# A change to a kernel

A Trainium2 kernel in Tile. Each change is traced through the code before it is run; then its result is given, and at the end why.

## The inputs

From the reference program:

~~~python
D_MODEL = 1024
BATCH = 1
SEQ = 1024
DEPTH = 1
SSM_HEADS = 16
SSM_HEAD_DIM = 64
SSM_WIDTH = SSM_HEADS * SSM_HEAD_DIM
SSM_GROUPS = 2
SSM_STATE = 128
CONV_WIDTH = 4
CHUNK = 128
CONV_DIM = SSM_WIDTH + 2 * SSM_GROUPS * SSM_STATE
ATT_HEADS = 16
ATT_HEAD_DIM = 64
ATT_WIDTH = ATT_HEADS * ATT_HEAD_DIM
Q_BLOCK = 128
MIX_WIDTH = SSM_WIDTH + ATT_WIDTH
D_FF = 4 * D_MODEL
SPLITS = [SSM_WIDTH,
          SSM_WIDTH + CONV_DIM,
          SSM_WIDTH + CONV_DIM + SSM_HEADS,
          SSM_WIDTH + CONV_DIM + SSM_HEADS + ATT_WIDTH,
          SSM_WIDTH + CONV_DIM + SSM_HEADS + 2 * ATT_WIDTH,
          SSM_WIDTH + CONV_DIM + SSM_HEADS + 3 * ATT_WIDTH]
IN_COLS = SPLITS[-1] + ATT_HEADS
DEEPNORM_ALPHA = (2.0 * DEPTH) ** 0.25
DEEPNORM_BETA = (8.0 * DEPTH) ** -0.25
LN_EPS = 1e-5
RMS_EPS = 1e-5
kernel_name = "hymba_ssd_fox_deepnorm_adaln"
_drawn_inputs = setup_inputs
def setup_inputs(seed: int = 0) -> dict:
    key = jax.random.key(seed)
    ks = jax.random.split(key, 24)
    f32 = jnp.float32
    nrm = lambda k, shape, s: jax.random.normal(k, shape, f32) * s
    dt0 = jnp.exp(jax.random.uniform(ks[6], (DEPTH, SSM_HEADS), f32,
                                     np.log(1e-3).astype(np.float32), np.log(1e-1).astype(np.float32)))
    return {
        "x": nrm(ks[0], (BATCH, SEQ, D_MODEL), 1.0),
        "c": nrm(ks[1], (BATCH, D_MODEL), 1.0),
        "w_ada": nrm(ks[2], (DEPTH, D_MODEL, 6 * D_MODEL), 0.5 * D_MODEL ** -0.5),
        "b_ada": nrm(ks[3], (DEPTH, 6 * D_MODEL), 0.01),
        "w_in": nrm(ks[4], (DEPTH, D_MODEL, IN_COLS), D_MODEL ** -0.5),
        "conv_w": nrm(ks[5], (DEPTH, CONV_WIDTH, CONV_DIM), CONV_WIDTH ** -0.5),
        "conv_b": nrm(ks[7], (DEPTH, CONV_DIM), 0.01),
        "dt_bias": dt0 + jnp.log(-jnp.expm1(-dt0)),
        "a_log": jnp.log(jax.random.uniform(ks[8], (DEPTH, SSM_HEADS), f32, 1.0, 16.0)),
        "d_skip": 1.0 + nrm(ks[9], (DEPTH, SSM_HEADS), 0.1),
        "ssm_norm_w": 1.0 + nrm(ks[10], (DEPTH, SSM_WIDTH), 0.05),
        "f_bias": jax.random.uniform(ks[11], (DEPTH, ATT_HEADS), f32, 1.0, 4.0),
        "attn_norm_w": 1.0 + nrm(ks[12], (DEPTH, ATT_WIDTH), 0.05),
        "w_out": nrm(ks[13], (DEPTH, MIX_WIDTH, D_MODEL), DEEPNORM_BETA * MIX_WIDTH ** -0.5),
        "ln1_g": 1.0 + nrm(ks[14], (DEPTH, D_MODEL), 0.05),
        "ln1_b": nrm(ks[15], (DEPTH, D_MODEL), 0.01),
        "w_ff_in": nrm(ks[16], (DEPTH, D_MODEL, D_FF), D_MODEL ** -0.5),
        "w_ff_out": nrm(ks[17], (DEPTH, D_FF, D_MODEL), DEEPNORM_BETA * D_FF ** -0.5),
        "ln2_g": 1.0 + nrm(ks[18], (DEPTH, D_MODEL), 0.05),
        "ln2_b": nrm(ks[19], (DEPTH, D_MODEL), 0.01),
    }
def setup_inputs(seed=0):
    import zlib
    import numpy as np
    out = dict(_drawn_inputs(seed))
    spreads = {}
    factors = {'b_ada': 3.593,
     'conv_b': 8.0,
     'ssm_norm_w': 3.402,
     'attn_norm_w': 3.369,
     'ln1_b': 5.587,
     'ln2_b': 5.694}
    for name, (base, spread) in spreads.items():
        noise = np.random.default_rng([zlib.crc32(name.encode()), seed]).standard_normal(out[name].shape)
        drawn = base * np.exp(spread * noise) if base else spread * noise
        out[name] = __import__('jax').numpy.asarray(drawn.astype(out[name].dtype))
    for name, factor in factors.items():
        out[name] = (out[name] * factor).astype(out[name].dtype)
    return out
~~~

## The kernel

This version passes the check below. Parts that the changes do not touch are left out, as marked.

~~~python
from contextlib import ExitStack, contextmanager
import concourse.bass as bass
import concourse.tile as tile
from concourse import mybir
from concourse.masks import make_identity
from concourse._compat import with_exitstack
F32 = mybir.dt.float32
F32R = mybir.dt.float32r
BF16 = mybir.dt.bfloat16
AF = mybir.ActivationFunctionType
ALU = mybir.AluOpType
PSUM = bass.MemoryType.PSUM
DRAM = bass.MemoryType.DRAM
P = 128
D = 1024
T = 1024
KT = D // P
TB = T // P
NH = 16
NPAIR = 8
NF = 32
ALPHA = 2.0 ** 0.25
LN_EPS = 1e-5
RMS_EPS = 1e-5
NEG = -1.0e30
TAPS = None
@with_exitstack
def layer_kernel(ctx, tc, x, xT, cols, rows3, w_ada, b_ada, w_in, w_dtf, w_out, ln_rows, w1, w2, out):
    nc = tc.nc
    def tap(name, t):
        if TAPS is not None and name in TAPS:
            shape = list(t.shape)
            o = nc.dram_tensor(f"tap_{name}", shape, F32, kind="ExternalOutput").ap()
            nc.sync.dma_start(out=o, in_=t)
    cst = ctx.enter_context(tc.tile_pool(name="cst", bufs=1))
    sb = ctx.enter_context(tc.tile_pool(name="sb", bufs=1))
    sm = ctx.enter_context(tc.tile_pool(name="sm", bufs=4))
    ps = ctx.enter_context(tc.tile_pool(name="ps", bufs=1, space=PSUM))
    dr = ctx.enter_context(tc.tile_pool(name="dr", bufs=1, space=DRAM))
    SLOTS = {"hx": 8, "qk": 8, "v": 4, "w": 3, "raw": 2, "P": 5, "pt": 4, "cum": 2, "misc": 3, "ex": 2}
    def T4(tag, name, dt=F32, shape=(P, 1024)):
        return sb.tile(list(shape), dt, name=name, tag=tag, bufs=SLOTS[tag])
    def R4(tag, name, shape=(P, 1024)):
        return T4(tag, name, F32R, shape)
    PB = {"mm": 1, "S": 2, "t": 2, "o": 1}
    def PT(tag, name, shape=(P, 512), dt=F32):
        return ps.tile(list(shape), dt, name=name, tag=tag, bufs=PB[tag])
    def mm(o, l, r, start, stop):
        nc.tensor.matmul(o, l, r, start=start, stop=stop)
    def load(o, i):
        return nc.sync.dma_start(out=o, in_=i)
    store = load
    @contextmanager
    def after(ins):
        with tc.issue_after(ins.ins):
            yield
    def split(raw, hi, lo, hi_eng="pool", scale=None, lo_eng="dve"):
        if scale is None:
            if hi_eng == "pool":
                nc.gpsimd.tensor_scalar(hi, raw, 1.0, 1.0, op0=ALU.mult, op1=ALU.mult)
            elif hi_eng == "act":
                nc.scalar.copy(hi, raw)
            else:
                nc.vector.tensor_copy(hi, raw)
            eng = nc.vector if lo_eng == "dve" else nc.gpsimd
            eng.tensor_tensor(lo, raw, hi.bitcast(F32), op=ALU.subtract)
        else:
            nc.scalar.activation(hi, raw, AF.Copy, scale=scale)
            nc.vector.scalar_tensor_tensor(lo, raw, scale, hi.bitcast(F32), op0=ALU.mult, op1=ALU.subtract)
    identf = cst.tile([P, P], F32, name="identf")
    make_identity(nc, identf)
    identb = cst.tile([P, P], BF16, name="identb")
    nc.vector.tensor_copy(identb, identf)
    ones = cst.tile([P, P], F32, name="ones")
    nc.vector.memset(ones, 1.0)
    tri = cst.tile([P, P], F32, name="tri")
    nc.gpsimd.affine_select(tri, ones, pattern=[[1, P]], compare_op=ALU.is_ge, fill=0.0, base=0,
                            channel_multiplier=-1)
    maskf = cst.tile([P, P], F32, name="maskf")
    nc.vector.memset(maskf, 0.0)
    nc.gpsimd.affine_select(maskf, maskf, pattern=[[-1, P]], compare_op=ALU.is_ge, fill=NEG, base=0,
                            channel_multiplier=1)
    maskb = cst.tile([P, P], BF16, name="maskb")
    nc.vector.tensor_copy(maskb, maskf)
    mhalf = cst.tile([P, 8], F32, name="mhalf")
    nc.vector.memset(mhalf, -0.5)
    sgn = cst.tile([P, 32], F32, name="sgn")
    nc.vector.memset(sgn[:, :16], 1.0)
    nc.vector.memset(sgn[:, 16:], -1.0)
    col = cst.tile([P, 156], F32, name="col")
    load(col, cols)
    b_t = col[:, 8:56]
    cw = col[:, 56:104].rearrange("p (a b) -> p a b", b=4)
    cb_ = col[:, 104:116]
    dsk = col[:, 116:124]
    nw = col[:, 124:140]
    l1t = col[:, 140:156]
    c_act = cst.tile([P, KT], F32, name="c_act")
    nc.scalar.activation(c_act, col[:, 0:8], AF.Silu)
    SH1, SC1, G1, SH2, SC2, G2 = range(6)
    mod_t = cst.tile([P, 6, KT], F32, name="mod_t")
    def ada_sum(sec, j, tag, name):
        raw = T4(tag, "raw_ada", shape=(P, KT, P))
        load(raw, w_ada[sec * 8 + j])
        nc.gpsimd.tensor_tensor(raw, raw, c_act.unsqueeze(2).broadcast_to([P, KT, P]), op=ALU.mult)
        red = sb.tile([P, P], F32, name="ada_red", tag="q2", bufs=4)
        nc.vector.tensor_reduce(red, raw.rearrange("p k c -> p c k"), axis=mybir.AxisListType.X, op=ALU.add)
        return red
    hT = []
    marks = {}
    ADA_TAGS = ["P"] * 5 + ["pt"] * 4 + ["cum"] * 2 + ["P"] * 5
    HI_DVE = 5
    PE_ADA = 2
    def h_tile(j):
        pst = PT("t", "ada_ps", (P, 2))
        for i, sec in enumerate((SC1, SH1)):
            if j < PE_ADA:
                raw = T4(ADA_TAGS[2 * j + i], "raw_ada", shape=(P, KT, P))
                load(raw, w_ada[sec * 8 + j])
                for k in range(KT):
                    mm(pst[:, i:i + 1], raw[:, k, :], c_act[:, k:k + 1], k == 0, k == KT - 1)
            else:
                mm(pst[:, i:i + 1], ada_sum(sec, j, ADA_TAGS[2 * j + i], "r"), ones[:, 0:1], True, True)
        nc.vector.scalar_tensor_tensor(mod_t[:, SC1, j:j + 1], pst[:, 0:1], 1.0, b_t[:, 8 + j:9 + j],
                                       op0=ALU.add, op1=ALU.add)
        nc.vector.tensor_tensor(mod_t[:, SH1, j:j + 1], pst[:, 1:2], b_t[:, j:j + 1], op=ALU.add)
        xt = T4("v", "xt")
        marks["xt"] = load(xt, xT[j * P:(j + 1) * P, :])
        nc.scalar.activation(xt, xt, AF.Identity, scale=mod_t[:, SC1, j:j + 1], bias=mod_t[:, SH1, j:j + 1])
        t = sb.tile([P, 2, T], F32R, name="h_hl", tag="hx", bufs=SLOTS["hx"])
        split(xt, t[:, 0, :], t[:, 1, :], "dve" if j >= HI_DVE else "act")
        hT.append((t[:, 0, :], t[:, 1, :]))
    NP = NF // 2
    NS = NP - 2
    ND = NS // 2
    w2r = w2.rearrange("(n i p) d -> p i n d", i=2, p=P)
    w2t = [dr.tile([4, P, 2, 512], F32, name=f"w2t{i}") for i in range(ND)]
    w2_left = list(range(NS))
    def w2_sums():
        if not w2_left:
            return
        n = w2_left.pop(0)
        t = T4("ex", "w2_b", shape=(P, 2, 2, 512))
        load(t, w2r[:, :, n, :].rearrange("p i (h c) -> p i h c", h=2))
        b11, b12, b21, b22 = t[:, 0, 0], t[:, 0, 1], t[:, 1, 0], t[:, 1, 1]
        for o, x_, y_ in ((b11, b12, b11), (b12, b22, b12), (b22, b22, b11), (b21, b21, b22)):
            nc.gpsimd.tensor_tensor(o, x_, y_, op=ALU.subtract)
        store(w2t[n // 2][:, :, n % 2, :].rearrange("o p c -> p o c"), t.rearrange("p i h c -> p (i h) c"))
    g_rows = {}
    gsum = {}
    def ada_rest(sec, j):
        red = ada_sum(sec, j, "raw", "r")
        yield
        pst = PT("mm", "adar_ps", (P, P))
        if sec in (G1, G2):
            mm(pst, ones, red, True, True)
            if j == 0:
                gsum[sec] = dr.tile([P, 1024], F32, name=f"grow{sec}")
            g = sb.tile([P, P], F32, name="ada_g", tag="q2", bufs=4)
            nc.vector.tensor_copy(g, pst)
            load(gsum[sec][:, j * P:(j + 1) * P], g)
        else:
            mm(pst[:, 0:1], red, ones[:, 0:1], True, True)
            nc.vector.tensor_tensor(mod_t[:, sec, j:j + 1], pst[:, 0:1], b_t[:, sec * 8 + j:sec * 8 + j + 1], op=ALU.add)
    rest = [(s, j) for s in (SC2, SH2, G2, G1) for j in range(8)]
    pend = []
    def ada_some(n):
        for g in pend:
            next(g, None)
        pend.clear()
        for _ in range(min(n, len(rest))):
            g = ada_rest(*rest.pop(0))
            next(g)
            pend.append(g)
    def w_prep(src, hi_eng="pool", tag="w"):
        raw = T4("raw", "raw_w", shape=(P, KT, P))
        ld = load(raw, src)
        w = []
        for kh in range(2):
            t = R4(tag, "w_hl", (P, 2, 4, P))
            split(raw[:, kh * 4:kh * 4 + 4, :], t[:, 0], t[:, 1], hi_eng)
            w.append(t)
        return w, ld
    def wk_(w, k):
        return w[k // 4][:, 0, k % 4, :], w[k // 4][:, 1, k % 4, :]
    def proj(w, half, M=P, o=None, tag="mm", ks=range(KT)):
        if o is None:
            o = PT(tag, "mm_ps")
        ts = slice(half * 512, half * 512 + 512)
        for k in ks:
            whi, wlo = wk_(w, k)
            mm(o[:M], whi, hT[k][0][:, ts], k == 0, False)
            mm(o[:M], whi, hT[k][1][:, ts], False, False)
            mm(o[:M], wlo, hT[k][0][:, ts], False, k == KT - 1)
        return o
    h_tile(0)
    dtf_w = T4("misc", "dtf_w", shape=(P, KT, 32))
    load(dtf_w, w_dtf)
    dtf_t = R4("misc", "dtf_hl", (P, 2, KT, 32))
    split(dtf_w, dtf_t[:, 0], dtf_t[:, 1], "dve")
    ZI, XI, QI, KI, VI = 0, 8, 20, 28, 36
    w_first = [w_prep(w_in[XI + 8], "dve")[0]]
    for j in range(1, KT):
        h_tile(j)
    row3 = cst.tile([P, 48], F32, name="row3")
    load(row3, rows3.partition_broadcast(P))
    dtfb = row3[:, 0:32]
    alog = row3[:, 32:48]
    dtf_raw = T4("misc", "dtf_raw")
    for half in range(2):
        o = proj([dtf_t[:, :, 0:4, :], dtf_t[:, :, 4:8, :]], half, 32, tag=("mm", "o")[half])
# ... lines 212 to 215 left out
    dtn = cst.tile([P, 8, 32], F32, name="dtn")
    nc.vector.tensor_tensor(dtn, tp, dtfb.unsqueeze(1).broadcast_to([P, 8, 32]), op=ALU.add)
    nc.vector.tensor_tensor(dtn, dtn, sgn.unsqueeze(1).broadcast_to([P, 8, 32]), op=ALU.mult)
    wk = T4("misc", "wk", shape=(P, 4, 256))
    u, s_, s2, q_ = (wk[:, i, :] for i in range(4))
    av = dtn.rearrange("p a b -> p (a b)")
    nc.vector.scalar_tensor_tensor(u, av, -1.0, av, op0=ALU.mult, op1=ALU.min)
    nc.scalar.activation(u, u, AF.Exp)
    nc.vector.tensor_scalar(s_, u, 2.0, None, op0=ALU.add)
    nc.vector.reciprocal(s_, s_)
# ... lines 226 to 233 left out
    an = cst.tile([P, 16], F32, name="an")
    nc.scalar.activation(an, alog, AF.Exp)
    al = T4("misc", "al", shape=(P, 8, 32))
    nc.vector.tensor_scalar(an, an, -1.0, None, op0=ALU.mult)
    nc.vector.tensor_tensor(al[:, :, :16], dtn[:, :, :16], an.unsqueeze(1).broadcast_to([P, 8, 16]), op=ALU.mult)
    nc.vector.tensor_copy(al[:, :, 16:], dtn[:, :, 16:])
    cst_ps = PT("t", "cs_ps", (P, 2, 8, 32))
    csp, ttp = cst_ps[:, 0], cst_ps[:, 1]
    for o, w in ((csp, tri), (ttp, ones)):
        mm(o.rearrange("p a b -> p (a b)"), w, al.rearrange("p a b -> p (a b)"), True, True)
    cs = cst.tile([P, 8, 32], F32, name="cs")
    tot = cst.tile([P, 8, 32], F32, name="tot")
    nc.vector.tensor_copy(tot, ttp)
    nc.vector.tensor_copy(cs, csp)
    dte = cst.tile([P, 8, 16], F32, name="dte")
    nc.vector.tensor_tensor(dte, tot[:, :, :16], cs[:, :, :16], op=ALU.subtract)
    nc.scalar.activation(dte, dte, AF.Exp)
    etot = cst.tile([P, 8, 16], F32, name="etot")
    nc.scalar.activation(etot, tot[:, :, :16], AF.Exp)
    rowd = dr.tile([32, T], F32, name="rowd")
    def row_form(first):
        rows = T4("misc", "rows")
        for hb in range(2):
            rp = PT("t", "r_ps")
            for b in range(4):
                nc.tensor.transpose(rp[:16, b * P:(b + 1) * P], cs[:, hb * 4 + b, first:first + 16], identf)
            nc.vector.tensor_copy(rows[:16, hb * 512:hb * 512 + 512], rp[:16])
        load(rowd[first:first + 16, :], rows[:16])
    row_form(0)
    def forget_rows():
        off = cst.tile([P, 8, 16], F32, name="off")
        nc.vector.tensor_copy(off[:, 0, :], tot[:, 0, 16:])
        for b in range(1, 7):
            nc.vector.tensor_tensor(off[:, b, :], off[:, b - 1, :], tot[:, b, 16:], op=ALU.add)
        nc.vector.tensor_tensor(cs[:, 1:, 16:], cs[:, 1:, 16:], off[:, 0:7, :], op=ALU.add)
        row_form(16)
    def conv_tile(i, utag, atag, w=None, pst=None):
# ... lines 271 to 278 left out
        for half in range(2):
            hs = slice(half * 512, half * 512 + 512)
            o = pst[:, hs] if pst is not None else proj(w, half, tag=("mm", "o")[half])
            nc.scalar.copy(u[:, hs], o)
            nc.scalar.activation(a[:, hs], o, AF.Identity, bias=cb_[:, i:i + 1], scale=cw[:, i, 3:4])
        for tapi in (2, 1, 0):
            s = 3 - tapi
            nc.vector.scalar_tensor_tensor(a[:, s:], u[:, :T - s], cw[:, i, tapi:tapi + 1], a[:, s:],
                                           op0=ALU.mult, op1=ALU.add)
        nc.scalar.activation(a, a, AF.Silu)
        return a
    def z_tile(i):
        w, _ = w_prep(w_in[ZI + i])
        z = T4("qk", "z_s")
        for half in range(2):
            o = proj(w, half, tag="t")
            nc.scalar.activation(z[:, half * 512:half * 512 + 512], o, AF.Silu)
        return z
    persist = ["P", "P", "P", "P", "P", "pt"]
    CT, BN, CBM = [], [], []
    def group_prep(g):
        wb = w_first[0] if g == 0 else None
        bT = conv_tile(8 + g, "qk", "qk", wb, PT("S", "b_ps", (P, 1024)) if g == 0 else None)
        cT = conv_tile(10 + g, "qk", persist[3 * g], None, PT("S", "c_ps", (P, 1024)) if g == 0 else None)
        bn = T4(persist[3 * g + 1], "b_nat", shape=(P, 8, P))
        cbm = T4(persist[3 * g + 2], "cbm", shape=(P, 8, P))
        btp = PT("S", "s2_ps", (P, 8, P))
        for b in range(8):
            nc.tensor.transpose(btp[:, b, :], bT[:, b * P:(b + 1) * P], identf)
        nc.scalar.copy(bn, btp)
        cbp = PT("S", "s2_ps", (P, 8, P))
        for b in range(8):
            mm(cbp[:, b, :], bT[:, b * P:(b + 1) * P], cT[:, b * P:(b + 1) * P], True, True)
        nc.vector.tensor_tensor(cbm, cbp, tri.unsqueeze(1).broadcast_to([P, 8, P]), op=ALU.mult)
        CT.append(cT)
        BN.append(bn)
        CBM.append(cbm)
    yd = dr.tile([16, P, T], F32, name="yd")
    def ssd(p, xs, z):
        g = p // 4
        h0 = 2 * p
        xp = PT("S", "s2_ps", (P, 8, P))
        for b in range(8):
            nc.tensor.transpose(xp[:, b, :], xs[:, b * P:(b + 1) * P], identf)
        xc = T4("qk", "xc", shape=(P, 8, 2, 64))
        xd = T4("qk", "xd", shape=(P, 8, 2, 64))
        nc.vector.tensor_tensor(xc, xp.rearrange("p c (h d) -> p c h d", h=2),
                                dtn[:, :, h0:h0 + 2].unsqueeze(3).broadcast_to([P, 8, 2, 64]), op=ALU.mult)
        nc.gpsimd.tensor_tensor(xd, xc, dte[:, :, h0:h0 + 2].unsqueeze(3).broadcast_to([P, 8, 2, 64]), op=ALU.mult)
        stp = PT("S", "s2_ps", (P, 8, P))
        for b in range(7):
            mm(stp[:, b, :], BN[g][:, b, :], xd[:, b, :, :].rearrange("p h d -> p (h d)"), True, True)
        pv = T4("pt", "prev", shape=(P, 8, P))
        nc.vector.memset(pv[:, 0, :], 0.0)
        for b in range(7):
            for h in range(2):
                hs = slice(h * 64, h * 64 + 64)
                nc.vector.scalar_tensor_tensor(pv[:, b + 1, hs], pv[:, b, hs], etot[:, b, h0 + h:h0 + h + 1],
                                               stp[:, b, hs], op0=ALU.mult, op1=ALU.add)
        ea = T4("misc", "ea")
        for h in range(2):
            load(ea[h * 64:h * 64 + 64, :], rowd[h0 + h:h0 + h + 1, :].broadcast_to([64, T]))
        nc.scalar.activation(ea, ea, AF.Exp)
        ydg = PT("S", "s2_ps", (P, 8, P))
        for h in range(2):
            ar = T4("cum", "arow", shape=(P, 8, P))
            load(ar.rearrange("p c l -> p (c l)"), rowd[h0 + h:h0 + h + 1, :].broadcast_to([P, T]))
            sc = T4("v", "scores", shape=(P, 8, P))
            nc.gpsimd.tensor_tensor(sc, ar, cs[:, :, h0 + h:h0 + h + 1].broadcast_to([P, 8, P]), op=ALU.subtract)
            nc.vector.tensor_scalar(sc, sc, 0.0, None, op0=ALU.min)
            nc.scalar.activation(sc, sc, AF.Exp)
            nc.vector.tensor_tensor(sc, sc, CBM[g], op=ALU.mult)
            for b in range(8):
                mm(ydg[h * 64:h * 64 + 64, b, :], xc[:, b, h, :], sc[:, b, :], True, True)
        yo = PT("S", "s2_ps", (P, 8, P))
        for b in range(8):
            mm(yo[:, b, :], pv[:, b, :], CT[g][:, b * P:(b + 1) * P], True, True)
        nc.vector.tensor_tensor(ea, yo.rearrange("p c d -> p (c d)"), ea, op=ALU.mult)
        nc.vector.tensor_tensor(ea, ydg.rearrange("p c d -> p (c d)"), ea, op=ALU.add)
        nc.vector.scalar_tensor_tensor(ea, xs, dsk[:, p:p + 1], ea, op0=ALU.mult, op1=ALU.add)
        if p == 0:
            tap("ssdy0", ea)
        nc.vector.tensor_tensor(ea, ea, z, op=ALU.mult)
        store(yd[p], ea)
    FR_AT = 0
    group_prep(0)
    with after(marks["xt"]):
        w_x = w_prep(w_in[XI])[0]
    xz = [(conv_tile(0, "qk", "qk", w_x), z_tile(0))]
    for p in range(NPAIR - 1):
        wn = w_prep(w_in[XI + p + 1])[0]
        ssd(p, *xz[p])
        xz.append((conv_tile(p + 1, "qk", "qk", wn), z_tile(p + 1)))
        if p == FR_AT:
            forget_rows()
        if p == 1:
            group_prep(1)
        ada_some(2)
    def qkv(p, st):
        ws = [w_prep(w_in[QI + p])]
        yield
        for n, idx, scale in (("q", KI + p, 0.125), ("k", VI + p, 1.0), ("v", None, None)):
            w, _ = ws[-1]
            if idx is not None:
                ws.append(w_prep(w_in[idx]))
                marks["w"] = ws[-1][1]
                st[n] = ts = [R4("qk", f"{n}_st") for _ in range(2)]
            else:
                vT = T4("misc", "vT")
                st["v"] = []
            for half in range(2):
                hs = slice(half * 512, half * 512 + 512)
                o = PT("mm" if p or half else "o", "mm_ps")
                proj(w, half, o=o, ks=range(0, 4))
                yield
                proj(w, half, o=o, ks=range(4, 8))
                if idx is not None:
                    e = sm.tile([P, 512], F32, name="qk_e", tag="o_half", bufs=2)
                    nc.scalar.activation(e, o, AF.Copy, scale=scale)
                    for h in range(2):
                        mine = slice(h * 64, h * 64 + 64)
                        other = slice(64 - h * 64, 128 - h * 64)
                        t = ts[h]
                        nc.gpsimd.tensor_scalar(t[mine, hs], e[mine, :], 1.0, 1.0, op0=ALU.mult, op1=ALU.mult)
                        nc.vector.tensor_tensor(t[other, hs], e[mine, :], t[mine, hs].bitcast(F32), op=ALU.subtract)
                else:
                    nc.scalar.copy(vT[:, hs], o)
                yield
        for half in range(2):
            vt = R4("v", "v_s", (P, 4, 2, P))
            o = PT("t", "t_ps", (P, 4, 2, 64))
            for b in range(4):
                nc.tensor.transpose(o[:, b, :, :].rearrange("p h d -> p (h d)"),
                                    vT[:, (half * 4 + b) * P:(half * 4 + b + 1) * P], identf)
            nc.scalar.copy(vt[:, :, :, 0:64], o)
            nc.vector.tensor_tensor(vt[:, :, :, 64:128], o, vt[:, :, :, 0:64].bitcast(F32), op=ALU.subtract)
            st["v"].append(vt)
            yield
    def probs(st, h, g, cum):
# ... lines 418 to 420 left out
        for i in range(2):
            tb = 2 * g + i
            W = (tb + 1) * P
            if g >= 2:
                sp = PT("S", "s_ps", (P, 1024))
                pt = T4("P", "probs")[:, :W]
            elif i == 0:
                sp2 = PT("S", "s_ps", (P, 1024))
                pt2 = T4("P", "probs")
                sp, pt = sp2, pt2[:, :W]
            else:
                sp, pt = sp2[:, 512:], pt2[:, W - P:2 * W - P]
            for s0 in range(0, W, 512):
                s1 = min(W, s0 + 512)
                last = s1 == W
                mm(sp[:, s0:s1], q1[:, tb * P:(tb + 1) * P], k[:, s0:s1], True, False)
                mm(sp[:, s0:s1], q2[:, i * P:(i + 1) * P], k[:, s0:s1], False, not last)
                if last:
                    mm(sp[:, tb * P:W], identb, maskb, False, True)
            m = sm.tile([P, 4], F32, name="m", tag="m", bufs=6)
            nc.vector.tensor_tensor_reduce(out=pt, in0=sp[:, :W], in1=cum[:, :W], op0=ALU.add,
                                           op1=ALU.max, scale=1.0, scalar=-3.0e38, accum_out=m[:, 0:1])
            nc.vector.tensor_scalar(m[:, 1:2], m[:, 0:1], -1.0, None, op0=ALU.mult)
            nc.scalar.activation(pt, pt, AF.Exp, bias=m[:, 1:2], scale=1.0, accum_out=m[:, 2:3])
            nc.vector.reciprocal(m[:, 3:4], m[:, 2:3])
            nc.gpsimd.tensor_scalar(pt, pt, m[:, 3:4], 1.0, op0=ALU.mult, op1=ALU.mult)
            out.append(pt)
        return out
    def swap(st, h, g):
        q1 = st["q"][h]
        t0 = 2 * g * P
        q2 = sb.tile([P, 256], F32R, name="q2", tag="q2", bufs=4)
        store(q2[0:64, :].bitcast(F32), q1[64:128, t0:t0 + 256].bitcast(F32))
        store(q2[64:128, :].bitcast(F32), q1[0:64, t0:t0 + 256].bitcast(F32))
        st.setdefault("q2", {})[h, g] = q2
    def weigh(st, h, g, pts, og):
        for cc in range(g + 1):
# ... lines 458 to 461 left out
            for sbi, ti, at in blocks:
                s = 2 * cc + sbi
                nc.tensor.transpose(tp[:, at:at + P], pts[ti][:, s * P:(s + 1) * P], identf)
            hl = R4("pt", "pt_hl", (P, 2, 512))
            nc.scalar.copy(hl[:, 0, :n], tp[:, :n])
            nc.vector.tensor_tensor(hl[:, 1, :n], tp[:, :n], hl[:, 0, :n].bitcast(F32), op=ALU.subtract)
            for sbi in range(2):
                s = 2 * cc + sbi
# ... lines 470 to 475 left out
    def finish(p, g, o, yT):
        gs = slice(g * 256, g * 256 + 256)
        for h in range(2):
            mine = slice(h * 64, h * 64 + 64)
            other = slice(64 - h * 64, 128 - h * 64)
            ot = sm.tile([P, 256], F32, name="o_half", tag="o_2", bufs=2)
            nc.scalar.copy(ot[mine, :], o[other, h, :])
            nc.vector.tensor_tensor(yT[mine, gs], o[mine, h, :], ot[mine, :], op=ALU.add)
        if g == 3:
# ... lines 485 to 487 left out
            if p == NPAIR - 1:
                marks["last"] = ld
    def mod_row(sec, tag, name):
        g = T4(tag, name)
        bb = T4("v", "b_row")
        load(g, gsum[sec])
        load(bb, b_ada[sec * 1024:(sec + 1) * 1024].unsqueeze(0).broadcast_to([P, 1024]))
        nc.vector.scalar_tensor_tensor(g, g, 1.0, bb, op0=ALU.add, op1=ALU.add)
        return g
    def row(i, tag, name):
        r = T4(tag, name) if tag != "hx" else sb.tile([P, 1024], F32, name=name, tag="hx", bufs=SLOTS["hx"])
        load(r, ln_rows[i:i + 1, :].broadcast_to([P, 1024]))
        return r
    def wout_prep(k, tag):
        raw = T4("raw", "raw_o")
        load(raw, w_out[k * P:(k + 1) * P, :])
        if tag == "hx":
            t = sb.tile([P, 2, 1024], F32R, name="wo_hl", tag="hx", bufs=SLOTS["hx"])
# ... lines 506 to 512 left out
        else:
            split(raw, hi, lo, scale=nw[:, k:k + 1])
        return hi, lo
    def y_block(part, tb, rtag):
        raw = T4(rtag, "y_raw", shape=(P, KT, P))
        with after(marks["last"] if part else marks["w"]):
            marks["y", part, tb] = load(raw, yd[part * 8:part * 8 + 8, :, tb * P:(tb + 1) * P].rearrange("k p t -> p k t"))
        parts = []
        for kh in range(2):
            t = R4("w" if "last" not in marks or (part, tb, kh) == (1, 0, 1) else "P", "y_hl", (P, 2, 4, P))
            split(raw[:, kh * 4:kh * 4 + 4, :], t[:, 0], t[:, 1], "act", lo_eng="pool" if part else "dve")
            parts.append(t)
        nc.scalar.activation(raw, raw, AF.Square)
        red = sb.tile([P, P], F32, name="sq_red", tag="q2", bufs=4)
        nc.vector.tensor_reduce(red, raw.rearrange("p k t -> p t k"), axis=mybir.AxisListType.X, op=ALU.add)
        return [parts, red]
    def y_rms(y):
        o = PT("S" if "last" in marks else "t", "rms_ps", (P, 2))
        mm(o[:, 0:1], y[1], ones[:, 0:1], True, True)
        r = sm.tile([P, 2], F32, name="r_rms", tag="r_rms", bufs=4)
        nc.vector.tensor_scalar(r[:, 0:1], o[:, 0:1], 1.0 / 1024.0, RMS_EPS, op0=ALU.mult, op1=ALU.add)
        nc.gpsimd.tensor_tensor(r[:, 1:2], r[:, 0:1], mhalf[:, 0:1], op=ALU.pow)
        y[1] = r[:, 1:2]
    def out_mm(o, y, wo, half, ks):
        ds = slice(half * 512, half * 512 + 512)
        for k in ks:
            yhi, ylo = y[0][k // 4][:, 0, k % 4, :], y[0][k // 4][:, 1, k % 4, :]
            mm(o, yhi, wo[k][0][:, ds], k == 0, False)
            mm(o, yhi, wo[k][1][:, ds], False, False)
            mm(o, ylo, wo[k][0][:, ds], False, k == KT - 1)
    u0d = dr.tile([TB, P, D], F32, name="u0d")
    def out_ssm(part1):
        y = y_block(0, 0, "raw")
        with after(marks["w"]):
            wo = [wout_prep(k, "hx") for k in range(KT)]
        yield
        y_rms(y)
        for tb in range(TB):
            u = T4("misc", "u0")
            nxt = None
            for half in range(2):
                ds = slice(half * 512, half * 512 + 512)
                if half == 0:
                    late = "last" in marks
                o = PT(("t", "t", "mm", "o")[(2 * tb + half) % 4] if late else "mm", "mm_ps")
                out_mm(o, y, wo, half, range(0, 4))
# ... lines 559 to 562 left out
                if half == 1 and nxt is not None:
                    y_rms(nxt)
                nc.scalar.activation(u[:, ds], o, AF.Copy, scale=y[1])
                yield
            store(u0d[tb], u)
            y = nxt
            tags = ["qk"] * 4 + ["pt"] * 2 + ["v", "w"]
            if tb == 1:
                with after(marks["y", 0, 2]):
                    part1["wo"] = [wout_prep(8 + k, tags[k]) for k in range(2)]
            if "last" in marks:
                with after(marks["y", 0, min(tb + 1, TB - 1)]):
                    k = len(part1["wo"])
                    part1["wo"] += [wout_prep(8 + i, tags[i]) for i in range(k, min(k + WO_STEP, KT))]
            if tb == Y1_AT:
                part1["y"] = y_block(1, 0, "cum")
    PIECES = {p: (0, 3, 1, 3) for p in range(NPAIR)}
    PIECES[6] = (2, 2, 3, 1)
    PIECES[7] = (0, 1, 2, 3)
    WO_STEP = 3
    Y1_AT = 5
    SSD_AT = 3
    QK_DONE = 13
    Q_DONE = 9
# ... lines 587 to 595 left out
    def start(unit):
        p, g, h = unit
        if g == 0 and h == 0:
            for hh in range(2):
                cum = T4("cum", "cumrow")
                marks["cum"] = load(cum, rowd[16 + 2 * p + hh:17 + 2 * p + hh, :].broadcast_to([P, T]))
                cums[hh] = cum
            ys[p] = T4("misc", "y_attT")
        return probs(sts[p], h, g, cums[h])
    done = {}
    def fills():
        for p in range(1, NPAIR):
            done[p] = 0
            for _ in qkv(p, sts[p]):
                done[p] += 1
                yield
            done[p] = 99
        yield from out_ssm(part1)
    fill = fills()
    def fill_to(p, count):
        while done.get(p, 0) < count:
            next(fill)
# ... lines 618 to 644 left out
    g2t = cst.tile([P, 8], F32, name="g2t")
    b2t = cst.tile([P, 8], F32, name="b2t")
# ... lines 647 to 649 left out
    def norm(u, o, last):
        st = sm.tile([P, 2, 6], F32, name="bn", tag="bn", bufs=2)
        mv = sm.tile([P, 4], F32, name="mv", tag="mv", bufs=2)
# ... lines 653 to 659 left out
        if last:
            nc.vector.scalar_tensor_tensor(mv[:, 2:3], mv[:, 0:1], -1.0, mv[:, 3:4], op0=ALU.mult, op1=ALU.mult)
            nc.vector.tensor_scalar(u[:, :512], u[:, :512], mv[:, 0:1], mv[:, 3:4], op0=ALU.subtract, op1=ALU.mult)
            nc.scalar.activation(u[:, 512:], u[:, 512:], AF.Identity, bias=mv[:, 2:3], scale=mv[:, 3:4])
        else:
            nc.vector.tensor_scalar(u, u, mv[:, 0:1], mv[:, 3:4], op0=ALU.subtract, op1=ALU.mult)
    for _ in fill:
        pass
    wo = part1["wo"]
    g1row = mod_row(G1, "v", "g1row")
    x2d = dr.tile([TB, P, D], F32, name="x2d")
    def add(eng, o, a, b):
        eng.tensor_tensor(o, a, b, op=ALU.add)
    def sub(eng, o, a, b):
        eng.tensor_tensor(o, a, b, op=ALU.subtract)
    def HX(name, dt=F32, shape=(P, 4, 512)):
        return sb.tile(list(shape), dt, name=name, tag="hx", bufs=SLOTS["hx"])
    hb_hl = {o: [HX("h2_hl", F32R, (P, 2, 2, 512)) for _ in range(2)] for o in (1, 2, 3)}
    hf = [HX("h2_f") for _ in range(2)]
    t2f, t3f = (T4("ex", n, shape=(P, 4, 512)) for n in ("h2_t2", "h2_t3"))
    def to_h2(tb, u):
        js = slice(tb % 4 * P, (tb % 4 + 1) * P)
        eng = nc.vector if tb >= TB - 2 else nc.gpsimd
        hts = []
        for hb in range(2):
# ... lines 685 to 690 left out
            else:
                ht = sm.tile([P, 4, P], F32, name="h2_t", tag="o_half", bufs=2)
            for b in range(4):
                k = hb * 4 + b
                nc.scalar.activation(ht[:, b, :], tp[:, b * P:(b + 1) * P], AF.Identity, bias=b2t[:, k:k + 1],
                                     scale=g2t[:, k:k + 1])
            hts.append(ht)
            o = (1, 2)[hb] if tb < 4 else (None, 3)[hb]
            if o:
# ... lines 700 to 710 left out
    def u_pre(tb):
        u = T4("misc", "u1")
        load(u, u0d[tb])
        xt = T4("raw", "x_t")
        load(xt, x[tb * P:(tb + 1) * P, :])
        nc.gpsimd.tensor_tensor(u, u, g1row, op=ALU.mult)
        nc.vector.scalar_tensor_tensor(u, xt, ALPHA, u, op0=ALU.mult, op1=ALU.add)
        return u
    y = part1["y"]
    y_rms(y)
    before = None
    u = u_pre(0)
    for tb in range(TB):
        ynext = y_block(1, tb + 1, "cum") if tb + 1 < TB else None
        os_ = []
        for half in range(2):
# ... lines 727 to 731 left out
            nc.vector.scalar_tensor_tensor(o, o, y[1], g1row[:, ds], op0=ALU.mult, op1=ALU.mult)
            os_.append(o)
        norm(u, os_, last=tb == TB - 1)
        if before is not None:
            to_h2(*before)
        before = (tb, u)
# ... lines 738 to 740 left out
    adr = [dr.tile([7, P, 2, 512], F32, name=f"ad{i}") for i in range(ND)]
    adl = dr.tile([4, P, 1024], F32, name="adl")
    def hop(o, k):
        t = hb_hl[o]
        if len(t) == 2:
            return t[k // 2][:, k % 2, 0, :], t[k // 2][:, k % 2, 1, :]
        return t[k][:, 0, :], t[k][:, 1, :]
    def h_split(o, src, tags):
        hb_hl[o] = []
        for k in range(4):
            t = R4(tags[k], "h2_s", (P, 2, 512))
            split(src(k), t[:, 0, :], t[:, 1, :], "act")
            hb_hl[o].append(t)
    optags = ["P", "P", "v", "P", "w", "P", "v", "P"]
    opn = [0]
    def w1_ops(n):
        tags = ("v", "w") if n == 0 else (("raw", "cum")[n % 2],) * 2
        r = []
        for i in range(2):
            t = T4(tags[i], "raw_w", shape=(P, KT, P))
            with after(marks["y", 1, 7]):
                load(t, w1[2 * n + i])
            r.append(t)
        a11, a12, a21, a22 = r[0][:, 0:4, :], r[0][:, 4:8, :], r[1][:, 0:4, :], r[1][:, 4:8, :]
        def op(src):
            t = R4(optags[opn[0] % len(optags)] if opn[0] >= 14 else "P", "w_op", (P, 2, 4, P))
            opn[0] += 1
            split(src, t[:, 0], t[:, 1], "act")
            return t
        if n == NP - 1:
            s3 = sm.tile([P, 4, P], F32, name="w_s3", tag="o_half", bufs=2)
# ... lines 772 to 785 left out
        if n < 2:
            s3 = T4("misc", "w_s3", shape=(P, 4, P))
        else:
            s3 = sm.tile([P, 4, P], F32, name="w_s3", tag="o_half", bufs=2)
# ... lines 790 to 798 left out
    class Pair:
        def __init__(self, n):
# ... lines 801 to 809 left out
            else:
                self.bank = {b: PT(t, "f_ps") for b, t in zip("XYZV", ("mm", "o", "t", "t"))}
            self.e = T4("ex", "f_e", shape=(P, 4, 512))
            self.c = HX("a_c")
            self.s = None
        def product(self, bank, first, last):
            o = self.bank[bank]
            i, w = self.ready.pop(0) if self.ready else next(self.w)
            for k in range(4):
                bhi, blo = hop(i, k)
                whi, wlo = w[:, 0, k, :], w[:, 1, k, :]
                for m, (l, r) in enumerate(((whi, bhi), (whi, blo), (wlo, bhi))):
                    nc.tensor.matmul(o, l, r, start=first and k == 0 and m == 0, stop=last and k == 3 and m == 2,
                                     skip_group_check=True)
        def run(self, steps):
            bank, c = self.bank, self.c
            p1, p5, u2, u3 = (self.e[:, i, :] for i in range(4))
            def square(i):
                nc.vector.scalar_tensor_tensor(c[:, i, :], c[:, i, :], 0.0, c[:, i, :], op0=ALU.max, op1=ALU.mult)
            for st in steps:
                if st == 1:
                    self.product("X", True, False)
                    nc.scalar.copy(p1, bank["X"])
                elif st == 2:
                    self.product("Y", True, True)
                    add(nc.vector, c[:, 0, :], bank["Y"], p1)
                    square(0)
                elif st == 5:
                    self.product("Z", True, False)
                    nc.scalar.copy(p5, bank["Z"])
                elif st == 6:
                    self.product("X", False, False)
                    nc.scalar.copy(u2, bank["X"])
                elif st == 4:
                    self.product("V", True, True)
                elif st == 7:
                    self.product("X", False, True)
                    nc.scalar.copy(u3, bank["X"])
                    add(nc.vector, c[:, 1, :], bank["V"], u3)
# ... lines 849 to 851 left out
                elif st == 3:
                    self.product("Z", False, True)
                    add(nc.vector, c[:, 3, :], bank["Z"], u2)
                    square(3)
                    self.out()
        def out(self):
# ... lines 858 to 864 left out
            store(ad[0:3, :, at, :].rearrange("o p c -> p o c"), c[:, 0:3, :])
            s, t = (T4("misc", "a_s", shape=(P, 2, 512)) for _ in range(2))
            a11, a12, a22, a21 = (c[:, i, :] for i in range(4))
            add(nc.gpsimd, s[:, 0, :], a21, a22)
# ... lines 869 to 873 left out
    ORDER = (1, 2, 5, 6, 4, 7, 3)
# ... lines 875 to 877 left out
    for p in first:
        p.ready.append(next(p.w))
    to_h2(*before)
    for p in first:
        zv = PT("S", "f_ps", (P, 1024))
        p.bank.update(Z=zv[:, :512], V=zv[:, 512:])
    h_split(5, lambda k: hf[0][:, k, :], ["qk"] * 4)
    h_split(6, lambda k: t2f[:, k, :], ["qk"] * 4)
    h_split(4, lambda k: hf[1][:, k, :], ["v", "v", "w", "w"])
    h_split(7, lambda k: t3f[:, k, :], ["pt"] * 4)
    for p in first:
        p.run(ORDER[2:])
    for n in range(2, NP):
        Pair(n).run(ORDER if n < NP - 1 else (5, 4, 1, 6, 7, 2, 3))
    AD = {1: 0, 2: 1, 4: 2, 5: 3, 6: 4, 7: 5, 3: 6}
    BD = {1: (0, 0), 2: (1, 0), 3: (1, 1)}
    TD = {5: 0, 7: 1, 4: 2, 6: 3}
    wtags = ["raw", "raw", "cum", "cum", "w", "w", "w"]
    wn = [0]
    atags = ["pt", "P"]
    def pair_split(al_, rw):
        ahl = [R4(t, "a_op") for t in atags]
        split(al_, ahl[0], ahl[1], "act")
        whl = [R4("qk", "w2_op") for _ in range(2)]
        split(rw, whl[0], whl[1], "act")
        return ahl, whl
    def raw_w2(src, shape=(P, 1024)):
        rw = T4(wtags[wn[0] % len(wtags)], "raw_w2", shape=shape)
        wn[0] += 1
        with after(marks["y", 1, 7]):
            load(rw, src)
        return rw
    def halves(t):
        return [t[i].rearrange("p (n c) -> p n c", n=2) for i in range(2)]
    def product(i, banks, first, last):
        for d in range(ND):
            if i in BD:
                r, h = BD[i]
                rw = raw_w2(w2r[:, r, 2 * d:2 * d + 2, h * 512:h * 512 + 512], (P, 2, 512))
            else:
                rw = raw_w2(w2t[d][TD[i]], (P, 2, 512))
            al_ = T4("v", "a_ld", shape=(P, 2, 512))
            load(al_, adr[d][AD[i]])
            ahl, whl = (halves(t) for t in pair_split(al_.rearrange("p n c -> p (n c)"),
                                                      rw.rearrange("p n c -> p (n c)")))
            for j in range(4):
                js = slice(j * P, (j + 1) * P)
                for n in range(2):
                    for m, (a_, w_) in enumerate(((0, 0), (0, 1), (1, 0))):
                        nc.tensor.matmul(banks[j], ahl[a_][:, n, js], whl[w_][:, n, :],
                                         start=first and d == 0 and n == 0 and m == 0,
                                         stop=last and d == ND - 1 and n == 1 and m == 2, skip_group_check=True)
    C = {}
    RES = {}
    def take(q, banks):
        C[q] = HX("c_acc")
        for j in range(4):
            nc.scalar.copy(C[q][:, j, :], banks[j])
    def more(q, banks):
        for j in range(4):
            add(nc.vector, C[q][:, j, :], banks[j], C[q][:, j, :])
    def gate(q, eng):
        h = q % 10 - 1
        for j in range(4):
            eng.tensor_tensor(C[q][:, j, :], C[q][:, j, :], g2row[:, h * 512:h * 512 + 512], op=ALU.mult)
            add(eng, C[q][:, j, :], C[q][:, j, :], RES[q][:, j, :])
    xb = [PT("S", "s_ps", (P, 1024)) for _ in range(2)]
    X = [xb[j // 2][:, j % 2 * 512:j % 2 * 512 + 512] for j in range(4)]
    product(1, X, True, False)
    take(11, X)
    Y = [PT(t, "y_ps") for t in ("mm", "o", "t", "t")]
    product(2, Y, True, True)
    more(11, Y)
    with after(marks["y", 1, 7]):
        ln1g = row(0, "misc", "ln1g")
        ln1b = row(1, "misc", "ln1b")
    nc.gpsimd.tensor_scalar(ln1g, ln1g, ALPHA, 1.0, op0=ALU.mult, op1=ALU.mult)
    nc.gpsimd.tensor_scalar(ln1b, ln1b, ALPHA, 1.0, op0=ALU.mult, op1=ALU.mult)
    for q in (11, 12, 21, 22):
        RES[q] = HX("res")
    for tb in range(TB):
        x2 = T4("misc", "x2")
        load(x2, x2d[tb])
        for h in range(2):
            ds = slice(h * 512, h * 512 + 512)
# ... lines 963 to 967 left out
    Y = [PT(t, "y_ps") for t in ("mm", "o", "t", "t")]
    product(5, Y, True, False)
    take(22, Y)
    product(7, X, False, False)
    more(22, X)
    with after(marks["y", 1, 7]):
        g2row = mod_row(G2, "misc", "g2row")
        ln2g = row(2, "misc", "ln2g")
        ln2b = row(3, "misc", "ln2b")
    gate(11, nc.gpsimd)
    gate(22, nc.gpsimd)
    product(3, Y, False, True)
    more(12, Y)
    gate(12, nc.gpsimd)
    product(4, X, False, True)
    C[21] = HX("c_acc")
    for j in range(4):
# ... lines 985 to 987 left out
    for i in range(4):
        al_ = T4("v", "a_ld")
        load(al_, adl[i])
        f = 2 * NS + i
        rw = raw_w2(w2[f * P:(f + 1) * P, :])
        nc.gpsimd.tensor_tensor(rw, rw, g2row, op=ALU.mult)
        a_, w_ = pair_split(al_, rw)
        fa.append(a_)
        fw.append(w_)
    def norm2(us, oh):
        st = sm.tile([P, 2, 6], F32, name="bn", tag="bn", bufs=2)
        mv = sm.tile([P, 4], F32, name="mv", tag="mv", bufs=2)
        for i in range(2):
            add(nc.vector, us[i], us[i], oh[i])
            nc.vector.bn_stats(st[:, i, :], us[i])
        nc.vector.bn_aggr(mv[:, 0:2], st)
        nc.vector.tensor_scalar(mv[:, 2:3], mv[:, 1:2], LN_EPS, None, op0=ALU.add)
        nc.gpsimd.tensor_tensor(mv[:, 3:4], mv[:, 2:3], mhalf[:, 0:1], op=ALU.pow)
        return mv
    for tb in range(TB):
# ... lines 1008 to 1020 left out
        for h, u in enumerate(us):
            ds = slice(h * 512, h * 512 + 512)
            if last:
                nc.vector.scalar_tensor_tensor(u, u, mv[:, 0:1], ln2g[:, ds], op0=ALU.subtract, op1=ALU.mult)
                nc.vector.scalar_tensor_tensor(u, u, mv[:, 3:4], ln2b[:, ds], op0=ALU.mult, op1=ALU.add)
            else:
                eng = (nc.gpsimd, nc.vector)[h]
                nc.scalar.activation(u, u, AF.Identity, bias=mv[:, 2:3], scale=mv[:, 3:4])
                eng.tensor_tensor(u, u, ln2g[:, ds], op=ALU.mult)
                eng.tensor_tensor(u, u, ln2b[:, ds], op=ALU.add)
            store(out[ts, ds], u)
_OUTS = [((1024, 1024), "float32")]
# ... lines 1033 to 1036 left out
    def cols(w, first, count):
        return w[:, first:first + count * 128].reshape(8, 128, count, 128).transpose(2, 1, 0, 3)
# ... lines 1039 to 1062 left out
def kernel(**inputs):
# ... lines 1064 to 1068 left out
    for name, a in laid.items():
        arrays[f"in_{name}_dram"] = a
        args.append(nc.dram_tensor(f"in_{name}_dram", a.shape, mybir.dt.from_np(a.dtype), kind="ExternalInput").ap())
    for i, (shape, dtype) in enumerate(_OUTS):
        args.append(nc.dram_tensor(f"out_{i}_dram", shape, F32, kind="ExternalOutput").ap())
    with tile.TileContext(nc, schedule_with_timeline_sim=True) as tc:
        layer_kernel(tc, *args)
    r = run_bass_kernel_spmd(nc, [arrays], core_ids=[0])
    return r.results[0]["out_0_dram"].reshape(1, 1024, 1024)
~~~

## The check

Each version is built for the chip and then run in the instruction-level simulator with its race detector on. The run must end, and the outputs must be finite and agree with the reference within bounds. A version can fail by a data race, a semaphore race, a deadlock, NaN or inf, wrong values, a read of memory that it has not written, or a refusal by the build. The simulator fills memory that was never written with NaN and refuses most reads of bytes that still belong to an earlier tile. Tile gives a tile its slot at its first write; tiles of one tag take their slots in the order in which the code first writes them, while other ready work may be reordered; a deadlock over slots is found when the kernel is built. The race detector takes semaphore waits and drains, with what follows from them, as order. Queue order serves between TensorE's matmuls and transposes, except in the row-tile case below; on another engine it does not order a compute instruction's write after an earlier compute instruction's read, whatever the distance. It also counts as data races, when nothing orders them, two engines on one PSUM bank and 32-partition quadrant, reads included; two matmuls from different row tiles of one tiling mode into one bank and quadrant; and two Pool instructions in which different Q7 cores both read or both write the same 16 partitions, the cores being counted from each operand's start partition. A wait on an engine's compute instruction covers its earlier compute instructions. Most reads of SBUF or PSUM bytes last written under another tensor's name are refused, padding included.

## Change 1, to the kernel above

~~~diff
--- before.py
+++ after.py
@@ -37,7 +37,7 @@
     sm = ctx.enter_context(tc.tile_pool(name="sm", bufs=4))
     ps = ctx.enter_context(tc.tile_pool(name="ps", bufs=1, space=PSUM))
     dr = ctx.enter_context(tc.tile_pool(name="dr", bufs=1, space=DRAM))
-    SLOTS = {"hx": 8, "qk": 8, "v": 4, "w": 3, "raw": 2, "P": 5, "pt": 4, "cum": 2, "misc": 3, "ex": 2}
+    SLOTS = {"hx": 8, "qk": 8, "v": 4, "w": 3, "raw": 2, "P": 6, "pt": 4, "cum": 2, "misc": 3, "ex": 2}
     def T4(tag, name, dt=F32, shape=(P, 1024)):
         return sb.tile(list(shape), dt, name=name, tag=tag, bufs=SLOTS[tag])
     def R4(tag, name, shape=(P, 1024)):
~~~

### Trace

1. The diff has one hunk and one line. `SLOTS` gives tag "P" six buffers in pool `sb` where it had five. No shape, index, PSUM bank, semaphore or instruction is altered. The users of "P" are `ADA_TAGS` tiles, `persist` tiles, `probs`, `y_hl`, `w_op`, `h2_s` through `optags`, and `a_op` through `atags`.

2. Size of one added slot. `T4("P", "probs")` is [128, 1024] fp32, 4096 bytes per partition. `b_nat` and `cbm` (P, 8, P), `y_hl` and `w_op` (P, 2, 4, P), and `raw_ada` (P, KT, P) each have 1024 elements, and `h2_s` (P, 2, 512) also has 1024. The slot is 4096 bytes, so the tag grows from 20480 to 24576 bytes.

3. Does rotation over six slots break an order? The tag still hands slots out in first-write order. A sixth buffer lets a tile wait on an older tile's release, or on none. With five slots the program already ran to its end; one more removes waits for a slot and adds none in that tag. `persist = ["P", "P", "P", "P", "P", "pt"]` holds five through the SSD phase, and under the change one "P" slot stays free there; nothing else in the printed lines takes "P" before `probs`. Tile derives the semaphores from the accesses, so no hand-kept wait depends on the count 5. This suspicion closes.

4. Does the SBUF still hold everything? All four on-chip pools are entered through `ctx.enter_context`, so they are live together for the whole kernel. Bytes per partition in `sb`, with five "P" slots:
 - hx: `h_hl` [P, 2, T] is 8192, times 8 = 65536.
 - qk 8 × 4096 = 32768; v 4 × 4096 = 16384; w 3 × 4096 = 12288; raw 2 × 4096 = 8192.
 - P 5 × 4096 = 20480; pt 4 × 4096 = 16384; cum 2 × 4096 = 8192; misc 3 × 4096 = 12288.
 - ex: `w2_b` (P, 2, 2, 512) is 8192, times 2 = 16384.
 - q2: `q2` [P, 256] is 1024, times 4 = 4096.
 The sum is 212992 bytes, exactly 208 KiB.

5. Pool `cst`, each tile rounded up to 32 bytes: identf 512, identb 256, ones 512, tri 512, maskf 512, maskb 256, mhalf 32, sgn 128, col 640, c_act 32, mod_t 192, row3 192, dtn 1024, an 64, cs 1024, tot 1024, dte 512, etot 512, off 512, g2t 32, b2t 32. The sum is 8512.

6. Pool `sm`: o_half (`qk_e` [P, 512]) 2 × 2048 = 4096; o_2 2 × 1024 = 2048; m 6 × 32 = 192; r_rms 4 × 32 = 128; bn 2 × 64 = 128; mv 2 × 32 = 64. The sum is 6656.

7. Total before the change: 212992 + 8512 + 6656 = 228160 bytes. That is above the 208 KiB (212992) that the Trainium skill's SBUF page gives as usable once the DMA-descriptor scratch is taken off, yet this version passes. Resolution: the build here cannot be withholding that full 16 KiB scratch. The bound that remains is the physical 224 KiB per partition that the same page states, 229376 bytes. The passing kernel sits 1216 bytes under it.

8. Total after the change: 228160 + 4096 = 232256 bytes. This exceeds 229376 by 2880. Can rounding account for it? Without any padding, col loses 16, off 64, m 96, r_rms 96, bn 32 and mv 32, together 336; 231920 is still 2544 over. The left-out lines can only add tiles to this sum, since all printed tags are already counted at their printed sizes.

9. Could a slot go unallocated if never needed? The tag is declared with `bufs=SLOTS[tag]`, and a tag reserves its `bufs` slots at the largest tile's size. The later stages also use "P" heavily (`w_op` takes it for the first 14 operands), so the sixth slot would be taken anyway. PSUM is unaffected: mm 1, S 2 × 2 banks, t 2, o 1 make eight banks as before.

10. Weighing: the order and deadlock suspicions close in step 3. The space total overruns the physical partition by about 2.5 to 2.8 KiB on every schedule, and it is met while the kernel is built, before any instruction is simulated. The forecast is that the build refuses the kernel for lack of SBUF space.

Verdict before the run: the build refuses it (chance of passing: 4 in 100).

### Result

The version was refused by the build.

~~~text
ValueError: Not enough space for pool "sm" with 6.5 kb per partition, max_allocated=0 in MemoryType.SB. There was 2.53125 kb per partition left
  Pool allocated at kernel.py:37
  line 1075, in kernel: layer_kernel(tc, *args)
~~~

## Trying a fix

Steps 8 and 10 found it: step 6's 6656 bytes are the message's 6.5 kb for pool "sm", against 2.53125 kb, 2592 bytes, left. A repair must free 4064 bytes elsewhere: one "w" slot, whose third-slot users move into the added "P" slot.

~~~diff
--- before.py
+++ after.py
@@ -38,5 +38,5 @@
     ps = ctx.enter_context(tc.tile_pool(name="ps", bufs=1, space=PSUM))
     dr = ctx.enter_context(tc.tile_pool(name="dr", bufs=1, space=DRAM))
-    SLOTS = {"hx": 8, "qk": 8, "v": 4, "w": 3, "raw": 2, "P": 6, "pt": 4, "cum": 2, "misc": 3, "ex": 2}
+    SLOTS = {"hx": 8, "qk": 8, "v": 4, "w": 2, "raw": 2, "P": 6, "pt": 4, "cum": 2, "misc": 3, "ex": 2}
     def T4(tag, name, dt=F32, shape=(P, 1024)):
         return sb.tile(list(shape), dt, name=name, tag=tag, bufs=SLOTS[tag])
@@ -520,5 +520,5 @@
         parts = []
         for kh in range(2):
-            t = R4("w" if "last" not in marks or (part, tb, kh) == (1, 0, 1) else "P", "y_hl", (P, 2, 4, P))
+            t = R4("w" if "last" not in marks else "P", "y_hl", (P, 2, 4, P))
             split(raw[:, kh * 4:kh * 4 + 4, :], t[:, 0], t[:, 1], "act", lo_eng="pool" if part else "dve")
             parts.append(t)
@@ -752,8 +752,8 @@
             split(src(k), t[:, 0, :], t[:, 1, :], "act")
             hb_hl[o].append(t)
-    optags = ["P", "P", "v", "P", "w", "P", "v", "P"]
+    optags = ["P", "P", "v", "P", "P", "P", "v", "P"]
     opn = [0]
     def w1_ops(n):
-        tags = ("v", "w") if n == 0 else (("raw", "cum")[n % 2],) * 2
+        tags = ("v", "P") if n == 0 else (("raw", "cum")[n % 2],) * 2
         r = []
         for i in range(2):
~~~

Dropping one "w" slot frees 4096 bytes against the 4064 missing, leaving 32. The last out-projection operand and the two `h2_s` tiles of `h_split(4, ...)` each fill both "w" slots, so the `y_hl`, `w_op` and `raw_w` tiles that needed a third go to "P", whose peak of `y_hl` tiles becomes six. The risk is a slot deadlock from `w_prep` overlapping the current weights, or from a left-out user of "w"; the printed dependencies still leave an order that ends. Chance of passing: 70 in 100.

The patched version passed the check.

The run confirms that one "w" slot gives `sm` room and that no slot deadlock follows; the patched version was not run on a chip. The patch cures the fault and keeps `"P": 6`, but gives up the third `w_hl` slot and part of the room added to "P". The peak of six `y_hl`, the last operand filling both "w" slots and the need of the `raw_w` tile for a third one are guesses that rest on left-out lines. No run tested the three rerouting lines, which stand in two hunks, apart from the dropped slot, or the dropped slot without them.

## Why change 1 failed

The rule comes from the message: the SBUF pools share one partition's space, and `sm` has to fit in what `cst` and `sb` leave. Nothing rotates into memory that was not reserved, so a tag takes all its `bufs` at its largest tile, used or not. Before the change, five "P" slots left `sm` its full size with 32 bytes to spare.

On a chip. The build refuses this version, so no program exists and nothing reaches a chip.

The trace in hindsight. Step 8 decided it: 4096 added bytes against a nearly full partition.

Step 7, "1216 bytes under it": the room left was 32 bytes. Step 8, "by 2880", and step 10, "about 2.5 to 2.8 KiB": the shortage is 4064 bytes. Step 8 also has "off 64"; `off` is 8 × 16 × 4 = 512 bytes and loses none, so the padding is 272, not 336.

Step 1, "`h2_s` through `optags`": `optags` serves `w_op`, and the printed `h_split` calls use "qk", "v", "w" and "pt". Step 3, "nothing else in the printed lines takes "P" before `probs`": `h_tile` puts ten `raw_ada` tiles in "P" through `ADA_TAGS`, and `persist` holds three "P" slots, not five, until `group_prep(1)` runs at `p == 1`.

Taking 229376 as the bound was a guess. With the printed `cst` tiles at 8512 bytes, the room comes to 217088 + 8512 + 2592 = 228192 bytes, 1184 below it. Unprinted tiles in `cst` or `sb`, or a lower builder ceiling, would explain the gap; the message does not say which. The result settles that more than 208 KiB is usable here, and the patched version, with the same total as the kernel before the change, fits again.

To carry over. When a change raises a tag's buffer count, multiply the added slots by the tag's largest tile and compare with the room the passing kernel leaves. Here one 4096-byte slot met 32 spare bytes.
